# A change to a kernel

A Trainium2 kernel in raw Bass. Each change is traced through the code before it is run; then its result is given, and at the end why.

## The inputs

From the reference program:

~~~python
D_MODEL = 1024
BATCH = 1
SEQ = 1024
DEPTH = 2
CHUNK = 64
N_MIXERS = 2
N_ATT_LAYERS = (DEPTH + 1) // 2
N_RWKV_LAYERS = DEPTH // 2
N_VRES = max(N_RWKV_LAYERS - 1, 0)
ATT_HEAD_DIM = 64
ATT_Q_HEADS = D_MODEL // ATT_HEAD_DIM
ATT_KV_HEADS = 4
ATT_GROUP = ATT_Q_HEADS // ATT_KV_HEADS
ATT_Q_DIM = ATT_Q_HEADS * ATT_HEAD_DIM
ATT_KV_DIM = ATT_KV_HEADS * ATT_HEAD_DIM
ATT_WINDOW = 128
WINDOW_CHUNKS = ATT_WINDOW // CHUNK
ROPE_THETA = 10000.0
MAX_POS_OFFSET = 4096
NEG_INF = -1e30
RWKV_HEAD = 64
RWKV_HEADS = D_MODEL // RWKV_HEAD
DECAY_LORA = 64
AAA_LORA = 64
MV_LORA = 32
GATE_LORA = 128
GN_EPS = 64e-5
FFN_HIDDEN = ((-(-8 * D_MODEL // 3) + 255) // 256) * 256
EPS = 1e-6
kernel_name = 'hybrid_swa_sink_rwkv7_adaln'
~~~

The reference program's inputs, by name, type and shape:

~~~text
x: float32 [1, 1024, 1024]
c: float32 [1, 1024]
positions: int32 [1, 1024]
ada_w: float32 [2, 1024, 6144]
ada_b: float32 [2, 6144]
norm1_g: float32 [2, 1024]
norm2_g: float32 [2, 1024]
attn_w_in: float32 [1, 1024, 1536]
attn_w_out: float32 [1, 1024, 1024]
attn_q_norm: float32 [1, 64]
attn_k_norm: float32 [1, 64]
attn_sinks: float32 [1, 16]
rk_mu: float32 [1, 6, 1024]
rk_w_rkv: float32 [1, 3, 1024, 1024]
rk_w0: float32 [1, 1024]
rk_w1: float32 [1, 1024, 64]
rk_w2: float32 [1, 64, 1024]
rk_a0: float32 [1, 1024]
rk_a1: float32 [1, 1024, 64]
rk_a2: float32 [1, 64, 1024]
rk_v0: float32 [0, 1024]
rk_v1: float32 [0, 1024, 32]
rk_v2: float32 [0, 32, 1024]
rk_g1: float32 [1, 1024, 128]
rk_g2: float32 [1, 128, 1024]
rk_k_k: float32 [1, 1024]
rk_k_a: float32 [1, 1024]
rk_r_k: float32 [1, 16, 64]
rk_ln_w: float32 [1, 1024]
rk_ln_b: float32 [1, 1024]
rk_w_out: float32 [1, 1024, 1024]
ffn_w_in: float32 [2, 1024, 5632]
ffn_w_out: float32 [2, 2816, 1024]
~~~

## The kernel

This version passes the check below. Parts that the changes do not touch are left out, as marked.

~~~python
import itertools
import math
from contextlib import ExitStack
import numpy as np
import concourse.bass as bass
from concourse import mybir
F32 = mybir.dt.float32
F32R = mybir.dt.float32r
I32 = mybir.dt.int32
ALU = mybir.AluOpType
ACT = mybir.ActivationFunctionType
AX = mybir.AxisListType
P = 128
D = 1024
S = 1024
# ... lines 16 to 19 left out
HEAD = 64
# ... lines 21 to 23 left out
VDIM = 256
CHUNK = 64
# ... lines 26 to 30 left out
PAIRS = KC
LEVELS = [1, 2, 4, 8, 16, 32]
# ... lines 33 to 52 left out
V_QKG = V_LNB + KC
# ... lines 54 to 56 left out
C_IDENT = 0
C_ONES = C_IDENT + P
# ... lines 59 to 64 left out
C_LEVEL = C_FIRST + P
# ... lines 66 to 95 left out
    def at(self, n):
        return self.sem, (self.base + n) * self.unit
    def passed(self, n):
        self.base += n
def build_program(nc, t):
    ctx = ExitStack()
    with ctx:
        stage = [0]
        def sb(name, shape, dt=F32, c=ctx):
            stage[0] += 1
            return c.enter_context(nc.sbuf_tensor(f"{name}_{stage[0]}", shape, dt))
# ... lines 107 to 128 left out
        ps = ctx.enter_context(nc.psum_tensor("ps", [P, 8, HALF], F32))
# ... lines 130 to 283 left out
        def projection_tiles(plan, norm_bank):
# ... lines 285 to 287 left out
            for h in range(NH):
                for p in range(3):
# ... lines 290 to 294 left out
                    first = [("lora1", n, k) for k in range(KC)]
                    second = [[("lora2", n, j)] for j in range(KC)]
                    more, last = [], None
# ... lines 298 to 331 left out
        def attention_steps(plan, h):
# ... lines 333 to 335 left out
            last = nu * (h + 1)
# ... lines 337 to 382 left out
        def layer_block(layer, plan, gate, act_in=None):
            NW, AHEAD = 4, 2
# ... lines 385 to 393 left out
            with ExitStack() as c:
# ... lines 395 to 466 left out
                with nc.Block() as block:
                    @block.sync
                    def _(sp):
                        loaded = [0]
                        def load(upto):
                            while loaded[0] < min(upto + 1, len(slots)):
                                n = loaded[0]
                                name, index, last = slots[n]
# ... lines 475 to 506 left out
                        for step, *e in plan.order:
# ... lines 508 to 515 left out
                            elif step == "shift":
# ... lines 517 to 523 left out
                                first = 1 if h == 0 else 0
# ... lines 525 to 598 left out
                    def _(act):
# ... lines 600 to 621 left out
                        for step, *e in plan.order:
                            if step == "part":
# ... lines 624 to 631 left out
                                elif kind == "qk" and stop == KC:
# ... lines 633 to 638 left out
                                    act.activation(qraw[(n - 1) % 2][:, :], ps[:, bank, :], ACT.Copy,
                                                   scale=vec[:, V_QKG + idx:V_QKG + idx + 1]).then_inc(*raw_done.up)
# ... lines 641 to 722 left out
                    def _(pe):
                        def chunks(x, k0, k1):
                            return lambda k: x[:, k0 + k, :]
                        def gemm(g, start, stop):
# ... lines 727 to 733 left out
                            if kind == "down":
                                if idx == 0:
                                    pe.wait_ge(*act_done.at(((n - 1 - NH * KC) // KC + 1) * FS))
                                for f, s in enumerate(use):
                                    ins = product(pe, out, lambda k: wh[s % NW][:, idx, :], lambda k: wl[s % NW][:, idx, :],
                                                  lambda k: ah[:, f, :], lambda k: al[:, f, :], kc=1, first=f == 0, last=f == FS - 1)
                            elif kind == "ada":
                                pe.wait_ge(*piece_done.at(n * KC))
                                for j in range(KC):
                                    ins = pe.matmul(out[:, j:j + 1], acc[(n - 1) % 2][:, j * P:(j + 1) * P], con[:, C_ONES:C_ONES + 1], start=True, stop=True)
                            elif kind == "v":
                                for q in range(2):
                                    tok = slice(h * HALF + (2 * idx + q) * P, h * HALF + (2 * idx + q + 1) * P)
                                    for i, s in enumerate(use):
# ... lines 748 to 750 left out
                                        ins = product(pe, out[:, q * VDIM:(q + 1) * VDIM], lambda k: hi[:, 4 * i + k, tok], lambda k: lo[:, 4 * i + k, tok],
                                                      lambda k: w_hi[:, k, :], lambda k: w_lo[:, k, :], kc=4, first=i == 0, last=i == 1)
                            else:
                                s, x = use[0] % NW, half[(3 * h + idx[0]) % 2] if kind == "rkv" else half[h]
                                for k in range(start, stop):
# ... lines 756 to 763 left out
                                    ins = product(pe, out, lambda _: wh[s][:, k, :], lambda _: wl[s][:, k, :],
# ... lines 765 to 774 left out
                        def scores(u):
# ... lines 776 to 780 left out
                            for j in range(GROUP):
                                for s, ch in ((0, 0), (1, 1), (0, 1), (1, 0)):
# ... lines 783 to 789 left out
                                    ins = pe.matmul(pair_bank(u, s)[ch * CHUNK:(ch + 1) * CHUNK, j, :], q, k, start=True, stop=True)
                            ins.then_inc(*sc_done.up)
                        def turn(u):
                            pe.wait_ge(*p_done.at(u + 1))
                            for s in range(2):
                                for j in range(GROUP):
                                    ins = pe.transpose(pair_bank(u, s)[:, j, :], pb[u % 2][:, s, j, :], con[:, C_IDENT:C_IDENT + P])
                                ins.then_inc(*tp_done[s].up)
                        def values(u):
# ... lines 799 to 803 left out
                            for ch in range(2):
                                for s in range(2):
                                    kv = (2 * a + s) * HEAD
                                    v = vsh[:, p % 4, kv:kv + HEAD] if ch == 0 else vt[:, p, kv:kv + HEAD]
                                    ins = pe.matmul(pair_bank(u, 0)[s * HEAD:(s + 1) * HEAD, :, ch * CHUNK:(ch + 1) * CHUNK], v,
# ... lines 809 to 1064 left out
        def wkv_phase():
# ... lines 1066 to 1068 left out
            RING, NL, QP = 3, 2, PAIRS // 2
            BLK = CHUNK // 2 ** NL
            NX, DP, DIAG = 2 * CHUNK // BLK, 2 * CHUNK // BLK * PAIRS, BLK + 1
            DSIZE = 2 * BLK * DIAG
            n_img, t_img = t["n_blocks"], t["t_blocks"]
            with ExitStack() as c:
                def st(name):
                    return sb(name, W8, c=c)
                def two(name):
                    return sb(name, [P, PAIRS, 2, CHUNK], c=c)
# ... lines 1079 to 1090 stand in the diff
                btok, ktok = [st(f"b_tok{b}") for b in range(RING)], [st(f"k_tok{b}") for b in range(RING)]
                vtok, gt, bonus = ([st(f"{x}{b}") for b in range(n)] for x, n in (("v_tok", RING), ("gate", 2), ("bonus", RING)))
                pend = [sb(f"p_end{b}", [P, PAIRS], c=c) for b in range(RING)]
                state, xst, ust = st("state"), st("x_st"), st("u_st")
# ... lines 1095 to 1098 left out
                names = ("tiles_in v_in kk_done t1_done l_done mx_done rn_done ar_done bb_done kb_done bonus_done nt_done "
                         "arb_done g_out sq_done_w ss_done rt_done_w e_done eq_done pend_done v_tok b_tok k_tok v_out "
                         "b_out k_out ka_step k2_done lq_done kkn_done b_done rk_step rk_done bonus_ps g1_done g2_done "
                         "lev_mask x_done_w w_done tr_done t_done xs_done xe_done us_done ue_done s_step s_done y_done_w "
                         "m_step yc_done ysq_done var_done yrt_done yrn_done ybd_done yf_done z1_done bias_done z_step "
                         "zeros sub_step sub_done chunk_used post_done").split()
                g = {n: sig("wkv_" + n, 16 if n in ("tiles_in", "v_in") else 1) for n in names}
                g_in = [sig(f"g_in{b}", 16) for b in range(2)]
                z_stored, n_out, nd_in, t_out, img_zero = (sig(x, 16) for x in ("z_stored", "n_out", "nd_in", "t_out", "img_zero"))
# ... lines 1108 to 1111 left out
                def per_pair(cols):
                    return cols.unsqueeze(2).to_broadcast(W8)
                def column(v):
                    return per_pair(vec[:, v:v + PAIRS])
                def bank(b, j0=0, j1=PAIRS):
                    return ps[:, b, j0 * CHUNK:j1 * CHUNK].rearrange("p (a n) -> p a n", n=CHUNK)
# ... lines 1118 to 1125 left out
                def diagonal(x, n):
                    return x[n * BLK * (W + 1):n * BLK * (W + 1) + BLK * W].rearrange("(r a n) -> a r n", a=PAIRS, n=CHUNK)[:, :, 0:BLK]
                W = PAIRS * CHUNK
                def corner(x, size, off, rows, cols):
                    count = BLK // (2 * size)
                    y = x[:, off:off + count * 2 * size * DIAG].rearrange("p (g y) -> p g y", g=count)[:, :, 0:rows * BLK]
                    return y.rearrange("p g (r n) -> p g r n", n=BLK)[:, :, :, 0:cols]
                def periods(period):
                    def at(c):
                        return c if 0 <= c < NC else None
                    for c in range(-RING, NC + 1):
                        period(at(c + 3), at(c + 2), at(c + 1), at(c), at(c - 1))
                with nc.Block() as block:
                    @block.sync
                    def _(sp):
# ... lines 1141 to 1148 left out
                        def load_values(ch):
                            sp.wait_ge(*g["bonus_done"].at(ch))
                            settle(sp)
                            sp.wait_ge(*g["v_tok"].at(ch))
                            sp.dma_start(vt_[:, :, :], scr[2, bass.ds(ch, 1)].rearrange("c p a n -> (c p) a n")).then_inc(*g["v_in"].up)
# ... lines 1154 to 1161 left out
                        def blocks_out(ch):
                            b = ch % 2
                            sp.wait_ge(*g["nt_done"].at(ch + 1))
                            settle(sp)
                            for h in range(2):
                                sp.dma_start(image(n_img[b, h]), nt[b][h * HEAD:(h + 1) * HEAD, :, :]).then_inc(*n_out.up)
                            sp.wait_ge(*n_out.at(2 * ch + 2))
                            sp.wait_ge(*g["sub_done"].at(ch))
                            for n in range(NX):
                                h, n_h = divmod(n, NX // 2)
                                sp.dma_start(nd[n * PAIRS:(n + 1) * PAIRS, 0:BLK * BLK].rearrange("p (r n) -> p r n", n=BLK),
                                             diagonal(n_img[b, h], n_h)).then_inc(*nd_in.up)
                        def blocks_back(ch):
                            b = ch % 2
                            sp.wait_ge(*g["sub_done"].at(ch + 1))
                            if ch == 0:
                                sp.wait_ge(*img_zero.at(8))
                            settle(sp)
                            for n in range(NX):
                                h, n_h = divmod(n, NX // 2)
                                rows = slice(n * PAIRS, (n + 1) * PAIRS)
                                for w, x in enumerate((td, td_t)):
                                    sp.dma_start(diagonal(t_img[b, w, h], n_h),
                                                 x[rows, 0:BLK * BLK].rearrange("p (r n) -> p r n", n=BLK)).then_inc(*t_out.up)
                            sp.wait_ge(*t_out.at(2 * NX * (ch + 1)))
                            sp.wait_ge(*g["tr_done"].at(max(4 * ch - 6, 0)))
                            for w, x in enumerate((tdiag, tdiag_t)):
                                for h in range(2):
                                    sp.dma_start(x[b][h * HEAD:(h + 1) * HEAD, :, :], image(t_img[b, w, h])).then_inc(*t_in[b].up)
                        for b in range(2):
                            for w in range(2):
# ... lines 1193 to 1210 stand in the diff
                    def _(pool):
                        pool.memset(state[:, :, :], 0.0).then_inc(*g["zeros"].up)
                        def keys(ch):
                            pool.wait_ge(*g["t1_done"].at(ch + 1))
                            pool.tensor_tensor(k2[:, :, :], k2[:, :, :], column(V_KA), ALU.mult).then_inc(*g["ka_step"].up)
                            pool.wait_ge(*g["ka_step"].at(ch + 1))
                            pool.tensor_tensor(k2[:, :, :], k2[:, :, :], kt_[:, :, :], ALU.add).then_inc(*g["k2_done"].up)
                            pool.wait_ge(*g["l_done"].at(ch + 1))
                            pool.tensor_tensor(lprev[:, :, :], lcum[:, :, :], st_[:, :, :], ALU.subtract).then_inc(*g["lq_done"].up)
                        def normed_keys(ch):
                            pool.wait_ge(*g["rn_done"].at(ch + 1))
                            pool.tensor_tensor(kk[:, :, :], kk[:, :, :], rn[:, :, :], ALU.mult).then_inc(*g["kkn_done"].up)
                            pool.wait_ge(*g["kkn_done"].at(ch + 1))
                            pool.tensor_tensor(bb[:, :, :], kk[:, :, :], at_[:, :, :], ALU.mult).then_inc(*g["b_done"].up)
                        def bonus_terms(ch):
                            pool.wait_ge(*g["k2_done"].at(ch + 1))
                            pool.tensor_tensor(rk[:, :, :], rt[:, :, :], k2[:, :, :], ALU.mult).then_inc(*g["rk_step"].up)
                            pool.wait_ge(*g["rk_step"].at(ch + 1))
                            pool.tensor_tensor(rk[:, :, :], rk[:, :, :], column(V_RK), ALU.mult).then_inc(*g["rk_done"].up)
                        def level_mask(ch, l):
                            pool.wait_ge(*g["nt_done"].at(ch + 1))
                            pool.wait_ge(*g["x_done_w"].at(max(4 * ch - 4, 0)))
                            first = C_LEVEL + (len(LEVELS) - NL + l) * CHUNK
                            pool.tensor_tensor(ntm[l][ch % 2][:, :, :], nt[ch % 2][:, :, :],
                                               con[:, first:first + CHUNK].unsqueeze(1).to_broadcast(W8), ALU.mult).then_inc(*g["lev_mask"].up)
                        def bonus_and_bias(ch):
                            pool.wait_ge(*g["bonus_done"].at(ch + 1))
                            pool.tensor_tensor(bias[:, :, :], bonus[ch % RING][:, :, :], column(V_LNB), ALU.add).then_inc(*g["bias_done"].up)
                        def finish(ch):
                            pool.wait_ge(*g["z1_done"].at(ch + 1))
                            pool.wait_ge(*g["bias_done"].at(ch + 1))
                            pool.tensor_tensor(z[:, :, :], z[:, :, :], bias[:, :, :], ALU.add).then_inc(*g["z_step"].up)
                            pool.wait_ge(*g["z_step"].at(ch + 1))
                            pool.wait_ge(*g_in[ch % 2].at(ch // 2 + 1))
# ... lines 1245 to 1255 stand in the diff
                                bonus_terms(x)
                            if zz is not None:
                                finish(zz)
# ... lines 1259 to 1262 left out
                    def _(act):
# ... lines 1264 to 1266 left out
                        def norm_root(ch):
# ... lines 1268 to 1270 left out
                            act.activation(rn[:, :, :], rn[:, :, :], ACT.Exp, scale=-0.5).then_inc(*g["rn_done"].up)
                        def decays(ch):
                            act.wait_ge(*g["l_done"].at(ch + 1))
                            act.activation(ep[:, :, :], lcum[:, :, :], ACT.Exp, scale=-DEC).then_inc(*g["e_done"].up)
                            act.activation(em[:, :, :], lcum[:, :, :], ACT.Exp, scale=DEC).then_inc(*g["e_done"].up)
                            act.wait_ge(*g["lq_done"].at(ch + 1))
                            act.activation(eq[:, :, :], lprev[:, :, :], ACT.Exp, scale=-DEC).then_inc(*g["eq_done"].up)
                        def end_decay(ch):
                            act.wait_ge(*g["e_done"].at(2 * ch + 2))
                            act.wait_ge(*g["s_done"].at(max(ch - 2, 0)))
                            act.activation(pend[ch % RING][:, :].unsqueeze(2), ep[:, :, CHUNK - 1:CHUNK], ACT.Copy).then_inc(*g["pend_done"].up)
                        def values_out(ch):
                            act.wait_ge(*g["v_tok"].at(ch + 1))
                            act.wait_ge(*g["chunk_used"].at(max(ch - 2, 0)))
                            act.activation(vtok[ch % RING][:, :, :], bank(6), ACT.Copy).then_inc(*g["v_out"].up)
                        def token_out(ch, which):
                            act.wait_ge(*g[("b_tok", "k_tok")[which]].at(ch + 1))
                            act.activation((btok, ktok)[which][ch % RING][:, :, :], bank(6), ACT.Copy).then_inc(*g[("b_out", "k_out")[which]].up)
                        def level(ch, l, q):
                            pairs = slice(q * QP, (q + 1) * QP)
                            act.wait_ge(*g["tr_done"].at(4 * ch + 2 * l + q + 1))
                            if l == 0:
                                act.activation(tinv[:, pairs, :], quarter(q), ACT.Copy)
                            act.activation((tinv_t, inv[ch % 2])[l][:, pairs, :], quarter(2 + q), ACT.Copy).then_inc(*g["t_done"].up)
# ... lines 1295 to 1297 left out
                        def root(ch):
                            act.wait_ge(*g["var_done"].at(ch + 1))
                            act.activation(var[:, :], var[:, :], ACT.Ln, scale=1.0 / HEAD,
# ... lines 1301 to 1311 stand in the diff
                                level(y, 1, 0), level(y, 1, 1)
                            if x is not None:
                                values_out(x)
                            if zz is not None:
                                square(zz)
                            if x is not None:
                                token_out(x, 0)
                            if zz is not None:
                                root(zz)
# ... lines 1321 to 1328 left out
                    def _(pe):
                        def norms(ch):
                            pe.wait_ge(*g["sq_done_w"].at(ch + 1))
                            pe.wait_ge(*g["z1_done"].at(max(ch - 3, 0)))
                            pe.matmul(ps[:, 7, :], con[:, C_BLOCK:C_BLOCK + P], flat(sq[:, :, :]),
                                      start=True, stop=True).then_inc(*g["ss_done"].up)
                        def bonus_sums(ch):
                            pe.wait_ge(*g["rk_done"].at(ch + 1))
                            pe.wait_ge(*g["mx_done"].at(ch + 1))
                            pe.wait_ge(*g["yc_done"].at(max(ch - 2, 0)))
                            pe.matmul(ps[:, 7, :], con[:, C_BLOCK:C_BLOCK + P], flat(rk[:, :, :]),
                                      start=True, stop=True).then_inc(*g["bonus_ps"].up)
                        def gram(ch, n):
                            if n == 0:
                                pe.wait_ge(*g["bb_done"].at(ch + 1))
                                pe.wait_ge(*g["g_out"].at(ch))
                            else:
                                pe.wait_ge(*g["kb_done"].at(ch + 1))
# ... lines 1347 to 1353 stand in the diff
                                pe.wait_ge(*g["v_in"].at(ch + 1))
                                pe.wait_ge(*g["s_step"].at(max(ch - 2, 0)))
                                pe.wait_ge(*g["k_out"].at(ch))
                            elif n == 1:
                                pe.wait_ge(*g["bb_done"].at(ch + 1))
                                pe.wait_ge(*g["v_out"].at(ch + 1))
                            else:
                                pe.wait_ge(*g["kb_done"].at(ch + 1))
                                pe.wait_ge(*g["b_out"].at(ch + 1))
                            for j, hs in heads(0, PAIRS):
                                ins = pe.matmul(bank(6)[hs, j, :], (vt_, bdec, kdec)[n][hs, j, :], idst[hs], start=True, stop=True)
                            ins.then_inc(*g[("v_tok", "b_tok", "k_tok")[n]].up)
                        def level_x(ch, l):
# ... lines 1367 to 1369 left out
                            for q in range(2):
# ... lines 1371 to 1374 left out
                                for j, hs in heads(0, QP):
                                    jj = q * QP + j
                                    ins = pe.matmul(quarter(q)[hs, j, :], ntm[l][ch % 2][hs, jj, :], (tdiag[ch % 2], tinv)[l][hs, jj, :],
                                                    start=True, stop=True)
                                ins.then_inc(*g["x_done_w"].up)
                        def level_t(ch, l):
                            old = (tdiag_t[ch % 2], tinv_t)[l]
                            for q in range(2):
                                pe.wait_ge(*g["w_done"].at(4 * ch + 2 * l + q + 1))
                                if l == 0:
                                    pe.wait_ge(*g["t_done"].at(4 * ch))
                                    for j, hs in heads(0, QP):
                                        jj = q * QP + j
                                        pe.matmul(quarter(q)[hs, j, :], old[hs, jj, :], wx[l][hs, jj, :], start=True, stop=True)
                                for j, hs in heads(0, QP):
                                    jj = q * QP + j
                                    ins = pe.matmul(quarter(2 + q)[hs, j, :], wx[l][hs, jj, :], old[hs, jj, :], start=True, stop=True)
                                ins.then_inc(*g["tr_done"].up)
                        def solve_x(ch):
                            b = ch % RING
                            pe.wait_ge(*g["s_done"].at(ch))
                            pe.wait_ge(*g["k_out"].at(min(ch + 3, NC)))
# ... lines 1397 to 1403 stand in the diff
                            pe.wait_ge(*g["t_done"].at(4 * (ch + 1)))
                            pe.wait_ge(*g["xe_done"].at(ch + 1))
                            for j, hs in heads(0, PAIRS):
                                ins = pe.matmul(bank(6)[hs, j, :], inv[ch % 2][hs, j, :], xst[hs, j, :], start=True, stop=True)
                            ins.then_inc(*g["us_done"].up)
                        def outputs(ch):
                            b = ch % RING
# ... lines 1411 to 1417 stand in the diff
                        def state_products(ch):
                            b = ch % RING
                            for j, hs in heads(0, PAIRS):
                                pe.matmul(bank(6)[hs, j, :], ktok[b][hs, j, :], vtok[b][hs, j, :], start=True, stop=False)
                                ins = pe.matmul(bank(6)[hs, j, :], btok[b][hs, j, :], ust[hs, j, :], start=False, stop=True)
                            ins.then_inc(*g["chunk_used"].up)
                        def by_feature(ch):
                            pe.wait_ge(*g["ybd_done"].at(ch + 1))
                            pe.wait_ge(*g["bonus_done"].at(min(ch + 4, NC)))
                            for j, hs in heads(0, PAIRS):
                                ins = pe.matmul(bank(7)[hs, j, :], yn[hs, j, :], idst[hs], start=True, stop=True)
                            ins.then_inc(*g["yf_done"].up)
                        def period(w, x, d, y, zz):
                            if zz is not None:
                                solve_x(zz)
                            if y is not None:
                                level_x(y, 0), level_t(y, 0)
                            if zz is not None:
                                solve_u(zz)
# ... lines 1437 to 1451 stand in the diff
                        periods(period)
                    @block.vector
                    def _(dve):
                        def begin(ch):
                            dve.wait_ge(*g["tiles_in"].at(4 * ch + 4))
                            dve.wait_ge(*g["kb_done"].at(ch))
# ... lines 1458 to 1472 stand in the diff
                            dve.scalar_tensor_tensor(ar[b][:, :, 0, :], kk[:, :, :], -1.0, eq[:, :, :], ALU.mult,
                                                     ALU.mult).then_inc(*g["ar_done"].up)
                            dve.wait_ge(*g["b_done"].at(ch + 1))
                            dve.tensor_tensor(bdec[:, :, :], bb[:, :, :], em[:, :, :], ALU.mult).then_inc(*g["bb_done"].up)
                        def decayed_keys(ch):
                            dve.wait_ge(*g["k2_done"].at(ch + 1))
                            dve.tensor_tensor(kdec[:, :, :], k2[:, :, :], em[:, :, :], ALU.mult).then_inc(*g["kb_done"].up)
                        def bonus_value(ch):
# ... lines 1481 to 1483 left out
                            dve.tensor_tensor(bonus[ch % RING][:, :, :], bank(7), vt_[:, :, :], ALU.mult).then_inc(*g["bonus_done"].up)
                        def grams():
                            return ps[:, 4:6, :].rearrange("p b (a s n) -> p (b a) s n", s=2, n=CHUNK)
                        def masked(out, which, mask):
                            return dve.tensor_tensor(out[:, :, :], grams()[:, :, which, :],
                                                     con[:, mask:mask + CHUNK].unsqueeze(1).to_broadcast(W8), ALU.mult)
                        def products_b(ch):
                            dve.wait_ge(*g["g1_done"].at(ch + 1))
                            dve.wait_ge(*g["lev_mask"].at(max(2 * ch - 2, 0)))
                            dve.wait_ge(*n_out.at(max(2 * ch - 2, 0)))
                            masked(nt[ch % 2], 0, C_STRICT).then_inc(*g["nt_done"].up)
                            dve.wait_ge(*g["chunk_used"].at(max(ch - 2, 0)))
                            masked(arb[ch % RING], 1, C_CAUSAL).then_inc(*g["arb_done"].up)
                        def products_k(ch):
                            b = ch % RING
                            dve.wait_ge(*g["g2_done"].at(ch + 1))
                            dve.wait_ge(*g["chunk_used"].at(max(ch - 2, 0)))
                            both = con[:, C_STRICT:C_STRICT + 2 * CHUNK].rearrange("p (s n) -> p s n", s=2)
                            dve.tensor_tensor(gk[b][:, :, :, :], grams(), both.unsqueeze(1).to_broadcast([P, PAIRS, 2, CHUNK]),
                                              ALU.mult).then_inc(*g["g_out"].up)
                        def level(ch, l, q):
                            pairs = slice(q * QP, (q + 1) * QP)
                            dve.wait_ge(*g["x_done_w"].at(4 * ch + 2 * l + q + 1))
                            dve.tensor_tensor(wx[l][:, pairs, :], quarter(q), idst.unsqueeze(1).to_broadcast([P, QP, CHUNK]),
                                              ALU.add).then_inc(*g["w_done"].up)
                        steps = [0]
                        def step(ins):
                            ins.then_inc(*g["sub_step"].up)
# ... lines 1512 to 1545 stand in the diff
                            dve.tensor_tensor(state[:, :, :], bank(6), state[:, :, :], ALU.add).then_inc(*g["s_step"].up)
                            dve.wait_ge(*g["s_step"].at(ch + 1))
                            dve.wait_ge(*g["pend_done"].at(ch + 1))
                            dve.tensor_tensor(state[:, :, :], state[:, :, :], per_pair(pend[b][:, :]), ALU.mult).then_inc(*g["s_done"].up)
                        def centre(ch):
                            dve.wait_ge(*g["y_done_w"].at(ch + 1))
                            dve.tensor_reduce(mean[:, :], bank(7), AX.X, ALU.add).then_inc(*g["m_step"].up)
                            dve.wait_ge(*g["m_step"].at(2 * ch + 1))
                            dve.tensor_scalar(mean[:, :], mean[:, :], -1.0 / HEAD, None, ALU.mult).then_inc(*g["m_step"].up)
                            dve.wait_ge(*g["m_step"].at(2 * ch + 2))
                            dve.tensor_tensor(yc[:, :, :], bank(7), per_pair(mean[:, :]), ALU.add).then_inc(*g["yc_done"].up)
                        def variance(ch):
                            dve.wait_ge(*g["ysq_done"].at(ch + 1))
                            dve.tensor_reduce(var[:, :], ysq[:, :, :], AX.X, ALU.add).then_inc(*g["var_done"].up)
                        def scale(ch):
                            dve.wait_ge(*g["yrn_done"].at(ch + 1))
                            dve.tensor_tensor(yn[:, :, :], yc[:, :, :], per_pair(var[:, :]), ALU.mult).then_inc(*g["ybd_done"].up)
                        def affine(ch):
                            dve.wait_ge(*g["yf_done"].at(ch + 1))
# ... lines 1565 to 1604 stand in the diff
            with ExitStack() as c:
                raw = [sb(f"z_raw{b}", [P, S], c=c) for b in range(2)]
                z_in = [sig(f"z_in{b}", 16) for b in range(2)]
                z_hi, z_lo = sig("z_hi"), sig("z_lo")
                with nc.Block() as block:
# ... lines 1610 to 1617 left out
                    def _(act):
                        for k in range(KC):
                            act.wait_ge(*z_in[k % 2].at(k // 2 + 1))
                            act.activation(hi[:, k, :], raw[k % 2][:, :], ACT.Copy).then_inc(*z_hi.up)
# ... lines 1622 to 1634 left out
def constants():
    con = np.zeros((P, C_ALL), np.float32)
    r = np.arange(P)
    con[:, C_IDENT:C_IDENT + P] = np.eye(P)
# ... lines 1639 to 1651 left out
    for n, size in enumerate(LEVELS):
# ... lines 1653 to 1722 left out
~~~

## The check

Each version is built for the chip and then run in the instruction-level simulator with its race detector on. The run must end, and the outputs must be finite and agree with the reference within bounds. A version can fail by a data race, a semaphore race, a deadlock, NaN or inf, wrong values, a read of memory that it has not written, or a refusal by the build. The simulator fills memory that was never written with NaN and refuses most reads of bytes that still belong to an earlier tile.

## Change 1, to the kernel above

~~~diff
--- before.py
+++ after.py
@@ -1079,12 +1079,12 @@
                 rt, kt_, vt_, st_, at_ = st("r"), st("k"), st("v"), st("decay_sig"), st("a")
                 kk, rn, k2, lcum, lprev = st("kk"), st("rn"), st("k2"), st("lcum"), st("lprev")
                 ep, em, eq, bb, rk, sq = st("e_pos"), st("e_neg"), st("e_prev"), st("b"), st("rk"), st("kk_sq")
-                ar = [two(f"ar{b}") for b in range(RING)]
+                ar = [two(f"ar{b}") for b in range(RING + 1)]
                 bdec, kdec, nt = st("b_dec"), st("k_dec"), [st(f"n_t{b}") for b in range(2)]
                 ntm = [[st(f"n_t_level{l}_{b}") for b in range(2)] for l in range(NL)]
                 wx, tinv, tinv_t = [st(f"one_plus_x{l}") for l in range(NL)], st("inv"), st("inv_t")
                 tdiag, tdiag_t = [st(f"diag{b}") for b in range(2)], [st(f"diag_t{b}") for b in range(2)]
-                nd, td, tmp, xd = (sb(x, [DP, size], c=c) for x, size in (("n_diag", DSIZE), ("t_diag", DSIZE), ("tmp", BLK ** 3 // 8), ("x_diag", BLK * BLK // 4)))
+                nd, td, eye, tmp, xd = (sb(x, [DP, size], c=c) for x, size in (("n_diag", BLK * BLK), ("t_diag", DSIZE), ("eye", BLK * DIAG), ("tmp", BLK ** 3 // 8), ("x_diag", BLK * BLK // 4)))
                 td_t = sb("t_diag_t", [DP, BLK * BLK], c=c)
                 gk, arb = [two(f"ar_k{b}") for b in range(RING)], [st(f"r_b{b}") for b in range(RING)]
                 inv = [st(f"inv_full_t{b}") for b in range(2)]
@@ -1193,18 +1193,18 @@
                                 for h in range(2):
                                     sp.dma_start(image(t_img[b, w, h]), state[h * HEAD:(h + 1) * HEAD, :, :]).then_inc(*img_zero.up)
                         def period(w, x, d, y, zz):
-                            if d is not None:
-                                blocks_out(d)
                             if y is not None:
                                 load_gate(y)
+                            if d is not None:
+                                blocks_back(d)
                             if w is not None:
                                 load_tiles(w)
-                            if d is not None:
-                                blocks_back(d)
+                            if x is not None:
+                                blocks_out(x)
+                            if w is not None:
+                                load_values(w)
                             if zz is not None:
                                 store_z(zz)
-                            if w is not None:
-                                load_values(w)
                         periods(period)
                         sp.wait_ge(*z_stored.at(NC))
                     @block.gpsimd
@@ -1245,11 +1245,9 @@
                             pool.tensor_tensor(z[:, :, :], z[:, :, :], gt[ch % 2][:, :, :], ALU.mult).then_inc(*g["post_done"].up)
                         def period(w, x, d, y, zz):
                             if d is not None:
-                                level_mask(d, 0)
+                                level_mask(d, 0), level_mask(d, 1)
                             if x is not None:
                                 normed_keys(x)
-                            if d is not None:
-                                level_mask(d, 1)
                             if zz is not None:
                                 bonus_and_bias(zz)
                             if x is not None:
@@ -1301,11 +1299,21 @@
                                            bias=con[:, C_GNEPS:C_GNEPS + 1]).then_inc(*g["yrt_done"].up)
                             act.wait_ge(*g["yrt_done"].at(ch + 1))
                             act.activation(var[:, :], var[:, :], ACT.Exp, scale=-0.5).then_inc(*g["yrn_done"].up)
+                        def take_x(ch):
+                            act.wait_ge(*g["xs_done"].at(ch + 1))
+                            act.activation(xst[:, :, :], bank(6), ACT.Copy).then_inc(*g["xe_done"].up)
+                        def take_u(ch):
+                            act.wait_ge(*g["us_done"].at(ch + 1))
+                            act.activation(ust[:, :, :], bank(6), ACT.Copy).then_inc(*g["ue_done"].up)
                         def period(w, x, d, y, zz):
+                            if zz is not None:
+                                take_x(zz)
                             if x is not None:
                                 norm_root(x)
                             if y is not None:
                                 level(y, 0, 0), level(y, 0, 1)
+                            if zz is not None:
+                                take_u(zz)
                             if x is not None:
                                 decays(x), end_decay(x)
                             if y is not None:
@@ -1347,7 +1355,7 @@
                                 pe.wait_ge(*g["arb_done"].at(ch + 1))
                             for j, hs in heads(0, PAIRS):
                                 ins = pe.matmul(ps[hs, 4 + j // 4, (j % 4) * P:(j % 4 + 1) * P], (bdec, kdec)[n][hs, j, :],
-                                                ar[ch % RING][hs, j, :, :].rearrange("p a n -> p (a n)"), start=True, stop=True)
+                                                ar[ch % (RING + 1)][hs, j, :, :].rearrange("p a n -> p (a n)"), start=True, stop=True)
                             ins.then_inc(*g[("g1_done", "g2_done")[n]].up)
                         def by_token(ch, n):
                             if n == 0:
@@ -1397,7 +1405,7 @@
                             pe.wait_ge(*g["g_out"].at(ch + 1))
                             for j, hs in heads(0, PAIRS):
                                 pe.matmul(bank(6)[hs, j, :], gk[b][hs, j, 0, :], vtok[b][hs, j, :], start=True, stop=False)
-                                ins = pe.matmul(bank(6)[hs, j, :], ar[b][hs, j, 0, :], state[hs, j, :], start=False, stop=True)
+                                ins = pe.matmul(bank(6)[hs, j, :], ar[ch % (RING + 1)][hs, j, 0, :], state[hs, j, :], start=False, stop=True)
                             ins.then_inc(*g["xs_done"].up)
                         def solve_u(ch):
                             b = ch % RING
@@ -1411,7 +1419,7 @@
                             pe.wait_ge(*g["ue_done"].at(ch + 1))
                             pe.wait_ge(*g["mx_done"].at(min(ch + 4, NC)))
                             for j, hs in heads(0, PAIRS):
-                                pe.matmul(bank(7)[hs, j, :], ar[b][hs, j, 1, :], state[hs, j, :], start=True, stop=False)
+                                pe.matmul(bank(7)[hs, j, :], ar[ch % (RING + 1)][hs, j, 1, :], state[hs, j, :], start=True, stop=False)
                                 pe.matmul(bank(7)[hs, j, :], gk[b][hs, j, 1, :], vtok[b][hs, j, :], start=False, stop=False)
                                 ins = pe.matmul(bank(7)[hs, j, :], arb[b][hs, j, :], ust[hs, j, :], start=False, stop=True)
                             ins.then_inc(*g["y_done_w"].up)
@@ -1437,15 +1445,19 @@
                             if y is not None:
                                 level_x(y, 1)
                             if zz is not None:
-                                outputs(zz), state_products(zz)
+                                outputs(zz)
+                            if x is not None:
+                                gram(x, 0)
+                            if zz is not None:
+                                state_products(zz)
                             if y is not None:
                                 level_t(y, 1)
                             if x is not None:
-                                by_token(x, 0), gram(x, 0), bonus_sums(x), by_token(x, 1)
+                                by_token(x, 0), by_token(x, 1), bonus_sums(x), gram(x, 1)
                             if zz is not None:
                                 by_feature(zz)
                             if x is not None:
-                                gram(x, 1), by_token(x, 2)
+                                by_token(x, 2)
                             if w is not None:
                                 norms(w)
                         pe.wait_ge(*g["zeros"].at(1))
@@ -1458,15 +1470,16 @@
                             dve.tensor_tensor(kk[:, :, :], kt_[:, :, :], column(V_KK), ALU.mult).then_inc(*g["kk_done"].up)
                             dve.scalar_tensor_tensor(k2[:, :, :], at_[:, :, :], 1.0, kt_[:, :, :], ALU.subtract,
                                                      ALU.mult).then_inc(*g["t1_done"].up)
+                        def decay_sums(ch):
                             dve.tensor_tensor_scan(flat(lcum[:, :, :]), reset[:, :], flat(st_[:, :, :]), 0.0,
                                                    ALU.mult, ALU.add).then_inc(*g["l_done"].up)
                         def bounded(ch):
                             dve.wait_ge(*g["ss_done"].at(ch + 1))
                             dve.tensor_scalar(rn[:, :, :], bank(7), 1e-24, None, ALU.max).then_inc(*g["mx_done"].up)
                         def decayed(ch):
-                            b = ch % RING
+                            b = ch % (RING + 1)
                             dve.wait_ge(*g["e_done"].at(2 * ch + 2))
-                            dve.wait_ge(*g["chunk_used"].at(max(ch - 2, 0)))
+                            dve.wait_ge(*g["chunk_used"].at(max(ch - 3, 0)))
                             dve.tensor_tensor(ar[b][:, :, 1, :], rt[:, :, :], ep[:, :, :], ALU.mult).then_inc(*g["ar_done"].up)
                             dve.wait_ge(*g["eq_done"].at(ch + 1))
                             dve.wait_ge(*g["kkn_done"].at(ch + 1))
@@ -1512,34 +1525,38 @@
                             steps[0] += 1
                             dve.wait_ge(*g["sub_step"].at(steps[0]))
                         def small_product(out, left, right, size, count):
-                            shape = [DP, count, size, size, size]
                             y = tmp[:, 0:count * size ** 3].rearrange("p (g i n k) -> p g i n k", i=size, n=size, k=size)
                             for n in range(count):
                                 ins = dve.tensor_tensor(y[:, n], left[:, n].unsqueeze(2).to_broadcast([DP, size, size, size]),
                                                         right[:, n].unsqueeze(1).to_broadcast([DP, size, size, size]), ALU.mult)
                             step(ins)
                             step(dve.tensor_reduce(out, y, AX.X, ALU.add))
-                        def substitute(ch):
-                            dve.wait_ge(*nd_in.at(NX * (ch + 1)))
-                            dve.wait_ge(*t_out.at(2 * NX * ch))
-                            step(dve.tensor_copy(corner(td, 1, BLK, 1, 1), corner(nd, 1, 1, 1, 1)))
-                            size = 2
-                            while size < BLK:
+                        def invert(ch, first, last):
+                            size = first
+                            if size == 1:
+                                dve.wait_ge(*nd_in.at(NX * (ch + 1)))
+                                dve.wait_ge(*t_out.at(2 * NX * ch))
+                                step(dve.tensor_tensor(td[:, 0:BLK * BLK].rearrange("p (i j) -> p i j", j=BLK),
+                                                       nd[:, 0:BLK * BLK].rearrange("p (j i) -> p i j", i=BLK),
+                                                       eye[:, 0:BLK * BLK].rearrange("p (i j) -> p i j", j=BLK), ALU.add))
+                                count = BLK // 4
+                                x = tmp[:, 0:2 * count].rearrange("p (g i) -> p g i", i=2)
+                                for left, right, out in ((corner(td, 2, 2 * BLK + 1, 2, 1)[:, :, :, 0], corner(td, 2, BLK, 1, 1)[:, :, :, 0], corner(td, 2, 2 * BLK, 2, 1)[:, :, :, 0]),
+                                                         (corner(td, 2, 2 * BLK, 1, 2)[:, :, 0, :], corner(td, 2, 2 * DIAG + BLK, 1, 1)[:, :, 0, :], corner(td, 2, 3 * BLK, 1, 2)[:, :, 0, :])):
+                                    step(dve.tensor_tensor(x, left, right.to_broadcast([DP, count, 2]), ALU.mult))
+                                    step(dve.tensor_tensor(out, out, x, ALU.add))
+                                size = 4
+                            while size <= last:
                                 count = BLK // (2 * size)
                                 x = xd[:, 0:count * size * size].rearrange("p (g i n) -> p g i n", g=count, n=size)
-                                small_product(x, corner(nd, size, size, size, size).rearrange("p g k i -> p g i k"),
+                                small_product(x, corner(td, size, size * BLK, size, size),
                                               corner(td, size, 0, size, size).rearrange("p g k n -> p g n k"), size, count)
                                 small_product(corner(td, size, size * BLK, size, size), corner(td, size, size * DIAG, size, size),
                                               x.rearrange("p g k n -> p g n k"), size, count)
                                 size *= 2
-                            dve.tensor_copy(td_t[:, :].rearrange("p (j i) -> p j i", i=BLK),
-                                            td[:, 0:BLK * BLK].rearrange("p (i j) -> p j i", j=BLK)).then_inc(*g["sub_done"].up)
-                        def take_x(ch):
-                            dve.wait_ge(*g["xs_done"].at(ch + 1))
-                            dve.tensor_copy(xst[:, :, :], bank(6)).then_inc(*g["xe_done"].up)
-                        def take_u(ch):
-                            dve.wait_ge(*g["us_done"].at(ch + 1))
-                            dve.tensor_copy(ust[:, :, :], bank(6)).then_inc(*g["ue_done"].up)
+                            if size == BLK:
+                                dve.tensor_copy(td_t[:, :].rearrange("p (j i) -> p j i", i=BLK),
+                                                td[:, 0:BLK * BLK].rearrange("p (i j) -> p j i", j=BLK)).then_inc(*g["sub_done"].up)
                         def new_state(ch):
                             b = ch % RING
                             dve.wait_ge(*g["chunk_used"].at(ch + 1))
@@ -1565,40 +1582,42 @@
                             dve.wait_ge(*z_stored.at(ch))
                             dve.tensor_tensor(z[:, :, :], bank(7), column(V_LNW), ALU.mult).then_inc(*g["z1_done"].up)
                         def period(w, x, d, y, zz):
-                            if zz is not None:
-                                take_x(zz)
+                            if d is not None:
+                                invert(d, 1, 2)
                             if x is not None:
                                 bounded(x)
                             if y is not None:
                                 level(y, 0, 0), level(y, 0, 1)
                             if d is not None:
-                                products_k(d)
-                            if zz is not None:
-                                take_u(zz)
+                                products_k(d), invert(d, 4, 4)
                             if y is not None:
                                 level(y, 1, 0), level(y, 1, 1)
+                            if d is not None:
+                                invert(d, 8, 8)
+                            if x is not None:
+                                decayed(x)
+                            if zz is not None:
+                                centre(zz)
+                            if x is not None:
+                                products_b(x)
                             if zz is not None:
                                 new_state(zz)
                             if x is not None:
-                                decayed(x)
-                            if d is not None:
-                                substitute(d)
+                                decayed_keys(x)
                             if zz is not None:
-                                centre(zz)
-                            if x is not None:
-                                products_b(x), decayed_keys(x)
-                            if zz is not None:
-                                variance(zz)
+                                variance(zz), scale(zz)
                             if x is not None:
                                 bonus_value(x)
-                            if zz is not None:
-                                scale(zz), affine(zz)
                             if w is not None:
                                 begin(w)
+                            if zz is not None:
+                                affine(zz)
+                            if w is not None:
+                                decay_sums(w)
                         dve.wait_ge(*g["zeros"].at(1))
-                        for x in (nd, td):
+                        for x in (eye, td):
                             step(dve.memset(x[:, :], 0.0))
-                        step(dve.memset(td[:, 0:BLK * DIAG].rearrange("p (g y) -> p g y", y=DIAG)[:, :, 0:1], 1.0))
+                        step(dve.memset(eye[:, 0:BLK * DIAG].rearrange("p (g y) -> p g y", y=DIAG)[:, :, 0:1], 1.0))
                         dve.wait_ge(*reset_in.at(1))
                         periods(period)
         def split_phase(hi, lo):
~~~

### Trace

1. The diff, hunk by hunk.
 - Allocation: `ar` has 4 buffers, `nd` shrinks to 256 columns, `eye` (272) is new.
 - sp: the order becomes load_gate(y), blocks_back(d), load_tiles(w), blocks_out(x), load_values(w), store_z(zz).
 - Pool: both level masks come first.
 - ACT: gains `take_x`, `take_u` (bank 6, `xst`, `ust`).
 - PE: `ar` is indexed modulo 4; gram(x,0) sits between outputs and state_products; bonus_sums follows by_token(x,1).
 - DVE: `decay_sums` is split from `begin`; `chunk_used` is waited at ch-3 in `decayed`; `substitute` becomes a three-part `invert`; the period is reordered; `eye` is initialised.

2. Space. `ar` adds 8·2·64·4 = 4096 bytes per partition, `eye` adds 1088, and `nd` gives back 1152: net 4032. The full total cannot be formed from the printed lines.

3. Constants: BLK=16, NX=8, DIAG=17, DP=64. `eye` is cleared over 272 columns, then 1.0 goes to columns 0, 17, ..., 255, the diagonal of a 16x16. Is `nd` unwritten anywhere now that its memset is gone? Eight DMAs each write 8 partitions by 256 columns, covering all 64x256, and `nd_in.at(NX * (ch + 1))` precedes the read. Closed.

4. Arithmetic of `invert`. `td` becomes I + nd transposed; `masked(nt[ch % 2], 0, C_STRICT)` leaves only the strict triangle. The old copy `corner(td, 1, BLK, 1, 1)` from `corner(nd, 1, 1, 1, 1)` shows the same transposition. At size 2, offset 33 is rows 2,3 column 1; offset 16 is element (1,0); offset 32 is rows 2,3 column 0: column 0 += column 1·t, which is N21·T11. Then row 2 (offset 32) times element (3,2) (offset 50) is added to row 3 (offset 48): T22 times that. The old formula agrees. Both operands have shape [64,4,2].

5. Sizes 4 and 8. `left` is now `td` at size·BLK, which still holds N21[i,k]; the old view of `nd` with k and i swapped gave the same element. The first product finishes reading before the second overwrites the corner, because each goes through `step`. For size 8, `tmp` needs 512 (has 512), `xd` needs 64 (has 64), and the furthest slice is 136+272 = 408 of 544. Call (1,2) ends with size=4 and no copy; (4,4) ends at 8; (8,8) ends at 16 and raises `sub_done` once. Count is right.

6. Blocks. Periods have w=c+3, x=c+2, d=c+1, y=c, zz=c-1. blocks_out(0) runs at c=-2 and invert(0) at c=-1. For `nd` reuse, `sub_done.at(ch)` covers invert(ch-1). For `td` and `td_t`, `t_out.at(2 * NX * ch)` covers blocks_back(ch-1), issued a period earlier. For `nt[b]`, products_b(x) waits n_out 2x-2 and lev_mask 2x-2, both covering chunk x-2. Are partial `n_out` counts ambiguous? sp waits 2ch+2 before the next pair is issued, so no. Image reuse: blocks_out(ch-1) already waited for `sub_done.at(ch-1)`, so chunk ch-2's reads had landed.

7. The `ar` ring. decayed(x) writes ar[x%4], last held by x-4. `chunk_used.at(x-3)` includes state_products(x-4), which follows that chunk's solve_x and outputs on PE. The Trainium skill says matmuls start and complete in program order. All printed readers use RING + 1.

8. The weakened wait may have protected `bdec`. Who orders by_token(x-1,1) before its rewrite? bonus_sums(x-1) now follows by_token(x-1,1) on PE, and DVE consumed bonus(x-1), in bonus_value, whose wait lines are unseen, before begin(x). A fully printed chain also exists: norms(x) comes after both, and bounded(x) waits `ss_done.at(ch + 1)` before decayed(x). That covers `kdec` too, since by_token(x-1,2) precedes norms(x).

9. The split scan. Can `lcum` be overwritten under readers? decayed(x) waited e_done and eq_done, and eq_done follows Pool's lprev through `lq_done`; decay_sums(w) is later. `em` is rewritten by ACT only after l_done, itself after decayed_keys. `k2`'s other readers finish through rk_done and kb_done before begin(w). `st_` is also read by Pool after l_done; load_tiles' waits are left out, so they are not judged beyond that.

10. Bank 6. solve_x, then take_x after xs_done; solve_u waits xe_done; take_u after us_done; outputs waits ue_done; state_products then rewrites bank 6; new_state reads; by_token(x,0) waits `s_step.at(max(ch - 2, 0))`, which includes zz. `xst` and `ust` rewrites follow xs_done and us_done of the new chunk, later on PE than the old readers. No overlap of ACT, DVE and PE is left.

11. Banks 4 and 5. gram(x,0) waits g_out.at(x), raised by products_k(d) earlier in this DVE period. gram(x,1) waits kb_done and arb_done. Bank 7: outputs waits mx_done through x; bonus_sums waits yc_done through zz; by_feature waits bonus_done through x; norms(w) waits z1_done through zz. Affine moving behind begin delays only the last.

12. Possible cycle: ACT's end_decay(x) waits `s_done.at(max(ch - 2, 0))`, which includes zz, before level(y,1). new_state(zz) is now behind decayed(x), centre(zz) and products_b(x). decayed needs e_done and eq_done, issued before end_decay, plus Pool's b_done, which needs only norm_root. centre needs outputs, hence take_u, also earlier on ACT. products_b needs gram(x,0) and chunk_used through zz; state_products comes after gram(x,0) with no wait on products_b. DVE's level(y,1) needs only level_x(y,1), before outputs on PE. The cycle does not close.

13. Later part: new_state frees by_token(x,0), then values_out, square, variance; by_token(x,1) waits v_out, then token_out, root, scale. bonus_value needs bonus_sums, which waits only rk, mx and yc. decayed_keys precedes these and frees gram(x,1). by_feature then needs ybd and bonus, both before affine. sp at load_values(w) waits bonus of x, which needs nothing later on sp. load_tiles(w) is behind blocks_back(d), whose sub_done comes before decayed(x).

14. Ends. At c=14, d=15 and x is absent; at c=16 only zz=15 remains. Waits use min(..., NC), so counts stop at 16. At the start, img_zero is waited in blocks_back(0), well before new_state(0) changes `state`.

15. No fault follows from the printed lines. The riskiest access is the rewrite of `bdec` and `ar` under the weaker chunk_used wait; `dve.wait_ge(*g["ss_done"].at(ch + 1))` closes the first and the fourth `ar` buffer closes the second. Left open are the hidden waits of load_tiles and level_x, and the SBUF total. The forecast is a pass.

Verdict before the run: it passes the check (chance of passing: 87 in 100).

### Result

The version failed with a data race.

~~~text
PsumBankConflict: PSUM bank conflict (core 0): PE WRITE(ps) and the earlier DVE READ(ps) both use PSUM bank 7, partitions 0-31, and nothing orders them: the earlier instruction is DVE instruction #1666 and engine PE is only synchronized with DVE instructions through #1665.
Prior Instruction I-23080 : DVE TensorTensor wait:S[z_stored]>=240 out=[dt.float32@z_139_set:[[512, 128], [1, 512]]] in=[dt.float32@ps_set+3584:[[4096, 128], [1, 512]], dt.float32@vec_2_set+216:[[266, 128], [1, 8], [0, 64]]] op=AluOpType.mult  update:S[wkv_z1_done]++1
Current Instruction I-21599 :  PE Matmult wait:S[v_out_or_wkv_mx_done]>=21 out=[dt.float32@ps_set+3584:[[4096, 64], [1, 64]]] in=[dt.float32@state_133_set:[[512, 64], [1, 64]], dt.float32@ar3_85_set+64:[[1024, 64], [1, 64]]] start_tensor_calc=True stop_tensor_calc=False tile_size=(64, 64) tile_position=(0, 0) 
~~~

## Trying a fix

The PE write is the first bank 7 matmul of `outputs`, with `ar3`; the DVE read is `affine`'s. In the last period only zz=15 remains (15 % 4 = 3). The capped `mx_done.at(min(ch + 4, NC))` was raised by `bounded(15)`, long before, and with y absent no `w_done` wait helps. PE therefore knows DVE only through `scale(14)`, by `ybd_done`: #1665. Next comes `affine(14)`, #1666, likely with a semaphore base of 1 behind 240. Before the change `take_x` and `take_u` were DVE instructions behind `affine(14)`, so `xe_done` and `ue_done` ordered it. Moving them to ACT removed that. `outputs(ch)` must wait for `z1_done` through ch-1, at the write itself. Other printed bank 6 and 7 writers keep waits that cover their readers.

~~~diff
--- before.py
+++ after.py
@@ -1419,4 +1419,5 @@
                             pe.wait_ge(*g["ue_done"].at(ch + 1))
                             pe.wait_ge(*g["mx_done"].at(min(ch + 4, NC)))
+                            pe.wait_ge(*g["z1_done"].at(ch))
                             for j, hs in heads(0, PAIRS):
                                 pe.matmul(bank(7)[hs, j, :], ar[ch % (RING + 1)][hs, j, 1, :], state[hs, j, :], start=True, stop=False)
~~~

`z1_done.at(ch)` is raised by `affine(ch-1)`, the last bank 7 read of the earlier DVE period, so `outputs(15)` now follows #1666. The wait cannot close a cycle: `affine(ch-1)` needs `by_feature(ch-1)`, earlier on PE, and a store of an older chunk. All printed increments of `z1_done` come from DVE in order, and no space is added. The main risk is a later fault in the final period or a wrong value that the race hid. Chance of passing: 90 in 100.

The patched version passed the check.

The run confirms that one wait on `z1_done` in `outputs` is enough for the check; the patched version was not run on a chip. The patch cures the fault. For chunks 1 to 14, `mx_done` or `w_done` already gave this order, so the overlap given up is that of `outputs(15)` with `affine(14)`. The copies stay on ACT. The semaphore base of 1 was a guess at left-out lines, and the run does not test it.

## Why change 1 failed

The rule that decides comes from the message and from the Trainium skill's page "PSUM — Partial Sum Buffer": a TensorE write and a VectorE read of one bank and quadrant must be ordered. By that page an overlap on a chip raises `PSUM_COLLISION` and can corrupt the read (not run).

Before the change, `ue_done` came from a DVE instruction, so it also covered `affine(ch-1)`, earlier in the DVE queue.

The trace in hindsight. Step 11 went wrong: "Bank 7: outputs waits mx_done through x". That holds only while x exists. Step 14 noticed that "Waits use min(..., NC), so counts stop at 16" and that at c=16 only zz=15 remains. It drew nothing from this about what a capped wait still orders.

Step 10 followed `take_x` and `take_u` to ACT through bank 6, `xst` and `ust`. It did not list what the old `ue_done` had also ordered on other banks.

Replaying c=15 and then c=16 shows the gap. PE runs `solve_x(15)`, `solve_u(15)`, `outputs(15)`. Their printed waits reach `s_done` of chunk 14, `g_out` of chunk 15, ACT's copies and an already met `mx_done`, and none reaches `z1_done`. So step 15's "No fault follows from the printed lines" was false, and neither access that it called riskiest was the one that failed.

To carry over. When a copy moves to another engine, list every earlier instruction of the old engine that its semaphore also ordered, on other PSUM banks too. Replay the last periods, where waits capped by `min(..., NC)` are already met and order nothing new.
